# A change to a kernel

A Trainium2 kernel in raw Bass. Each change is traced through the code before it is run; then its result is given, and at the end why.

## The inputs

From the reference program:

~~~python
D_MODEL = 1024
BATCH = 1
SEQ = 512
DEPTH = 2
GRID_W = 64
CTX_LEN = 256
FOUR_GROUPS = 4
FOUR_GC = D_MODEL // 8
FOUR_WIDTH = FOUR_GROUPS * FOUR_GC
NA_HEADS = 8
NA_HEAD_DIM = D_MODEL // 16
NA_WIDTH = NA_HEADS * NA_HEAD_DIM
NA_WIN_ROWS = 8
NA_WIN_COLS = 16
POOL_SIZES = (2, 4, 8, 16)
POOL_GC = D_MODEL // len(POOL_SIZES)
MLP_HIDDEN = 4 * D_MODEL
N_MOD = 6
RMS_EPS = 1e-6
N_EVEN = (DEPTH + 1) // 2
N_ODD = DEPTH // 2
DEPTH_2 = 1
ATTN_HEAD_DIM = 64
ATTN_Q_HEADS = 16
ATTN_KV_HEADS = 2
ATTN_GROUP = ATTN_Q_HEADS // ATTN_KV_HEADS
ATTN_WIDTH = ATTN_Q_HEADS * ATTN_HEAD_DIM
ATTN_KV_WIDTH = ATTN_KV_HEADS * ATTN_HEAD_DIM
WINDOW = 128
ATTN_BLOCK = 128
HGRN_EXPAND = 128
HGRN_HEADS = D_MODEL // HGRN_EXPAND
HGRN_K = HGRN_EXPAND
HGRN_V = D_MODEL // HGRN_HEADS
HGRN_KEY_WIDTH = HGRN_HEADS * HGRN_K
HGRN_WIDTH = HGRN_HEADS * HGRN_V
CHUNK = 64
FFN_HIDDEN = -(-(8 * D_MODEL) // (3 * 256)) * 256
EPS = 1e-6
NEG_INF = -1e30
IN_WIDTH = sum(IN_SPLITS)
def setup_inputs(seed=0):
    out = dict(first_inputs(seed))
    for name, value in second_inputs(seed + 1).items():
        if name != "x":
            out[name + "_2"] = value
    return out
def setup_inputs(seed=0):
    import zlib
    import numpy as np
    out = dict(_drawn_inputs(seed))
    spreads = {}
    factors = {'norm1_g': 5.946,
     'q_norm_g': 8.0,
     'k_norm_g': 8.0,
     'rpb': 8.0,
     'norm_mix_g_2': 4.952,
     'b_in_2': 8.0,
     'attn_sinks_2': 58.927,
     'hgrn_lb_logits_2': 8.0,
     'hgrn_norm_g_2': 8.0,
     'norm_ffn_g_2': 3.247}
    for name, (base, spread) in spreads.items():
        noise = np.random.default_rng([zlib.crc32(name.encode()), seed]).standard_normal(out[name].shape)
        drawn = base * np.exp(spread * noise) if base else spread * noise
        out[name] = __import__('jax').numpy.asarray(drawn.astype(out[name].dtype))
    for name, factor in factors.items():
        out[name] = (out[name] * factor).astype(out[name].dtype)
    return out
~~~

## The kernel

This version passes the check below. Parts that the changes do not touch are left out, as marked.

~~~python
from contextlib import ExitStack
import numpy as np
import concourse.bass as bass
from concourse import mybir
F32 = mybir.dt.float32
F32R = mybir.dt.float32r
ALU = mybir.AluOpType
ACT = mybir.ActivationFunctionType
AX_X = mybir.AxisListType.X
P = 128
D = 1024
KC = D // P
S = 512
L = 256
BC = 256
# ... lines 16 to 18 left out
KB = 1024
# ... lines 20 to 25 left out
FG = 4
# ... lines 27 to 38 left out
PLAIN = {"mlp0": 0, "pool": 1, "mlp1": 2, "mix2": 3, "ffn": 4}
EARLY = {"mlp0": 0, "mlp1": 1, "mix2": 2, "ffn": 3}
COLUMNS = ("ctx", "pool")
# ... lines 42 to 48 stand in the diff
HG_HEADS = 8
def build_program(nc, t):
    es = ExitStack()
    with es:
        def sem(name):
            return es.enter_context(nc.semaphore(name))
        base = 16512
        def at(name, shape, dt, offset):
            return nc.alloc_sbuf_tensor_at(name, shape, dt, offset=base + offset)
        o = 0
        h = at("h", [P, KC, S], F32, o); o += 16 * KB
        uh = at("uh", [P, KC, S], F32R, o); o += 16 * KB
        ul = at("ul", [P, KC, S], F32R, o); o += 16 * KB
        sqx = at("sqx", [P, KC, S], F32, 32 * KB)
        RAW0 = o
# ... lines 64 to 92 left out
        mraw = at("mraw", [P, 2, 2, D], F32, A + 48 * KB)
        tab = at("tab", [P, NH * ROWS, 48], F32, A + 48 * KB)
        tm = at("tm", [P, 2, 2, S], F32, A + 60 * KB)
        cs = at("cs", [P, 2 * P], F32, A + 78 * KB)
# ... lines 97 to 104 stand in the diff
        sq = at("sq", [P, 2, S], F32, A + 80 * KB)
        tt = at("tt", [P, 2, S], F32, A + 84 * KB)
        ysb = at("ysb", [P, 2, 4, P], F32, RAW0 + 12 * KB)
        cw = at("cw", [P, FG, 2 * P], F32, RAW0 + 8 * KB)
        sqs0 = at("sqs0", [P, S], F32, A + 88 * KB)
        sqs1 = at("sqs1", [P, S], F32, A + 72 * KB)
        mask = at("mask", [P, 3, 256], F32, RAW0 + 28 * KB)
        csilb = at("csilb", [P, D], F32, A + 88 * KB)
# ... lines 113 to 123 left out
        prow = at("prow", [P, FG, BC], F32, A + 88 * KB)
        band = at("band", [P, 3, FG, 144], F32, A)
        zt = at("zt", [P, FG, 4, BC], F32, A + 16 * KB)
# ... lines 127 to 162 left out
        bank = [nc.alloc_psum_tensor(f"bank{i}", [P, S], F32) for i in range(8)]
        raw_full = [sem(f"raw_full{i}") for i in range(RAW)]
        split_hi, split_lo = sem("split_hi"), sem("split_lo")
        bank_full = [sem(f"bank_full{i}") for i in range(4)]
        bank_free = [sem(f"bank_free{i}") for i in range(4)]
        c_in, const_in, vec_in, x_in, ctx_in = sem("c_in"), sem("const_in"), sem("vec_in"), [sem(f"x_in{i}") for i in range(2)], sem("ctx_in")
        modf_in = [sem(f"modf_in{i}") for i in range(8)]
        mraw_full = [sem(f"mraw_full{i}") for i in range(2)]
        mdot_done, mcol_ready, crow_full, crow_ready = sem("mdot_done"), sem("mcol_ready"), sem("crow_full"), sem("crow_ready")
        csil_ready, csilp_zero, csilp_ready, c_added, rows_full, rows_copied, mod0_full, mod0_ready, gx_ready = (
            sem("csil_ready"), sem("csilp_zero"), sem("csilp_ready"), sem("c_added"), sem("rows_full"), sem("rows_copied"),
            sem("mod0_full"), sem("mod0_ready"), sem("gx_ready"))
        sq_summed, sq_ready, sq_added, sum_full, root_ready, rstd_ready, rms_full = (
            sem("sq_summed"), sem("sq_ready"), sem("sq_added"), sem("sum_full"), sem("root_ready"), sem("rstd_ready"), sem("rms_full"))
        t_ready, uhi_ready, ulo_ready = sem("t_ready"), sem("uhi_ready"), sem("ulo_ready")
        gain_ready = sem("gain_ready")
        xhi_ready, xlo_ready, rsb_ready, first_done = sem("xhi_ready"), sem("xlo_ready"), sem("rsb_ready"), sem("first_done")
        ccol_full, ccol_ready = sem("ccol_full"), sem("ccol_ready")
        srow_full, srow_ready = sem("srow_full"), sem("srow_ready")
        ctx_full, ctx_free = sem("ctx_full"), sem("ctx_free")
        vwin_in, tab_in, dft_in, w4_in = (
# ... lines 184 to 192 stand in the diff
        pt_full, pt_copied, o_full, o_hi, o_lo = sem("pt_full"), sem("pt_copied"), sem("o_full"), sem("o_hi"), sem("o_lo")
        square_ready, a_hi, a_lo = sem("square_ready"), sem("a_hi"), sem("a_lo")
        prow_full, prow_ready = sem("prow_full"), sem("prow_ready")
        band_in, yp_full, yp_free = sem("band_in"), sem("yp_full"), sem("yp_free")
        b2_in, lb_ready = sem("b2_in"), sem("lb_ready")
        s2_full, smax2, sink_in, p2_exp, p2_recip, p2_norm = (
            sem("s2_full"), sem("smax2"), sem("sink_in"), sem("p2_exp"), sem("p2_recip"), sem("p2_norm"))
        pt2_full, pt2_copied, o2_full, o2_hi, o2_lo = sem("pt2_full"), sem("pt2_copied"), sem("o2_full"), sem("o2_hi"), sem("o2_lo")
        merged_ready, ga_open = sem("merged_ready"), sem("ga_open")
        GB_GATE = (gq0, sg, gq2, gq3)
        hg_in, att_zero = sem("hg_in"), sem("att_zero")
        q_sig, f_sig, k_done, f_lin, f_log = sem("q_sig"), sem("f_sig"), sem("k_done"), sem("f_lin"), sem("f_log")
        cum_ready, diff_ready, ex_done, qd_done, kd_done, qb_done, kr_done = (
            sem("cum_ready"), sem("diff_ready"), sem("ex_done"), sem("qd_done"), sem("kd_done"), sem("qb_done"), sem("kr_done"))
        krt_full, krt_copied, att_full, att_done, upd_full, st_done, oh_full = (
            sem("krt_full"), sem("krt_copied"), sem("att_full"), sem("att_done"), sem("upd_full"), sem("st_done"), sem("oh_full"))
        osq_ready, osum_full, oroot_ready, orstd_ready, on_ready, on_gated, yh_ready = (
            sem("osq_ready"), sem("osum_full"), sem("oroot_ready"), sem("orstd_ready"), sem("on_ready"), sem("on_gated"), sem("yh_ready"))
        y_hi, y_lo, m_hi, m_lo = sem("y_hi"), sem("y_lo"), sem("m_hi"), sem("m_lo")
        gs_ready, gz_ready, zv_ready, z_hi, z_lo, out_ready = (
            sem("gs_ready"), sem("gz_ready"), sem("zv_ready"), sem("z_hi"), sem("z_lo"), sem("out_ready"))
        out_done = sem("out_done")
        S_BANKS = (4, 5, 0)
        def s_bank(i, e):
            return bank[S_BANKS[(2 * i + e) % 3]]
        def table_of(i):
# ... lines 219 to 224 stand in the diff
        def keys2(n):
            return 2 * P if n else P
# ... lines 227 to 233 left out
        def f32(x):
            return x.bitcast(F32)
        def mod(layer, j, k):
            return modc[:, 48 * layer + 8 * j + k:48 * layer + 8 * j + k + 1]
        def place(b, per=0):
# ... lines 239 to 249 left out
        def chunks_of(b, per=0):
            return 2 if not per and FIRST["pool"] <= b < FIRST["pool"] + 4 else KC
        def wait_block(eng, b, q=0, per=0):
            eng.wait_ge(bank_full[bank_of(b, 1)], used(b, q, per) + 1)
# ... lines 254 to 283 left out
        def gain_x(k, e):
            return gm[:, 0:2, :].rearrange("p a k -> p (a k)")[:, 2 * k + e:2 * k + e + 1]
# ... lines 286 to 291 stand in the diff
                return uh, ul
            return (mh, ml) if name in ("mlp1", "mix2") else (ah, al)
# ... lines 294 to 325 left out
        def _(sp):
# ... lines 327 to 331 left out
            def load_mod(m, q=0, per=0):
                if m < 2 and not per:
                    sp.wait_ge(mod0_full, 8)
                else:
                    mod_summed(sp, m - 2, q, per)
                sp.dma_start(mod_part(m), t["w_modr"][count(m, q, per)]).then_inc(mraw_full[m % 2], 16)
# ... lines 338 to 353 left out
            for b in range(8):
                if 4 <= b + 2 <= 8:
                    load(b + 2, t["w_in"][b + 2] if b < 6 else t["w_out"][0])
                if 2 * b < MOD_EARLY:
                    load_mod(2 * b)
                    load_mod(2 * b + 1)
# ... lines 360 to 367 left out
                if b == 5:
# ... lines 369 to 371 left out
                    mod_summed(sp, MOD_EARLY - 1)
                    for c in range(QC):
# ... lines 374 to 384 stand in the diff
            sp.wait_ge(four_full, FG)
            load(9, t["w_out"][1])
            load(10, t["w_out"][2])
            load(11, t["w_out"][3])
            load_mod(12)
            load_mod(13)
            m0 = FIRST["mlp0"]
            after_block = {4: (14,), 5: (15,), 6: (16,), 7: (17,), 8: (18, 19), 9: (20,), 10: (21, 22), 11: (23,), 12: (24,), 13: (25,), 14: (26,), 15: (27,)}
            for n in range(16):
# ... lines 394 to 396 left out
                for m in after_block.get(n, ()):
                    load_mod(m)
            with sp.Fori(2, 4) as q:
                for j in range(8):
                    load(m0 + j, (t["w1_0"] if j < 4 else t["w2_0"])[4 * q + j % 4], q, 8)
                    if j >= 2:
                        load_mod(16 + j - 2, q, 6)
            b0 = FIRST["pool"]
            for g in range(FG):
# ... lines 406 to 448 left out
        def _(act):
            def split(b, q=0, per=0, part=None):
                s = b % RAW
                nk = chunks_of(b, per)
                if part == 1:
                    act.activation(wh[:, b % 2, nk // 2:nk], raw[:, s, nk // 2:nk], ACT.Copy).then_inc(split_hi, 4)
# ... lines 455 to 464 left out
                act.activation(wh[:, slot, c:c + nk], raw[:, s, 0:nk], ACT.Copy).then_inc(split_hi, 4)
# ... lines 466 to 485 left out
            def root(name, n=S):
# ... lines 487 to 489 left out
                act.activation(out, norm_banks(name)[0][:, 0:c], ACT.Sqrt, bias=eps_col, scale=P / D).then_inc(root_ready, 1)
# ... lines 491 to 508 left out
            def rows_out(u):
                act.wait_ge(rows_full, u + 1)
                act.activation(modrow[:, u % 2, :], bank[4 + u % 2][:, 0:2 * P], ACT.Copy).then_inc(rows_copied, 1)
# ... lines 512 to 517 left out
            for k in range(KC):
                act.wait_ge(t_ready, k + 1)
                act.activation(uh[:, k, :], tt[:, k % 2, :], ACT.Identity, bias=mx[:, k, 0, 0:1]).then_inc(uhi_ready, 1)
# ... lines 521 to 543 left out
            for b in range(8):
                if b:
                    split(b + 1)
                if b in (1, 2):
                    act.wait_ge(ctx_full, b)
                    act.activation(vc[:, :, BC * (b - 1):BC * b], bank[3 + b][:].rearrange("p (a n) -> p a n", a=2), ACT.Copy).then_inc(ctx_free, 1)
# ... lines 550 to 552 left out
                for half in range(2):
# ... lines 554 to 560 left out
                    if b < 2:
                        act.wait_ge(bank_full[bi], used(b) + 1)
                        act.activation(vnat[:, 2 * half:2 * half + 2, BC * b:BC * b + BC],
                                       bank[bi][:].rearrange("p (a n) -> p a n", a=2), ACT.Copy).then_inc(bank_free[bi], 1)
                    if b >= 6:
# ... lines 566 to 568 left out
                        act.activation(fT[:, 2 * (b - 6) + half, :], bank[bi][:], ACT.Copy).then_inc(bank_free[bi], 1)
            def y_copy(g):
                act.wait_ge(y_full, g + 1)
# ... lines 572 to 580 stand in the diff
                    act.wait_ge(smax, 2 * i + e + 1)
                    act.activation(x, x, ACT.Exp, scale=-1.0, bias=stat[:, 3 + 10 * (i % 2), e:e + 1],
                                   accum_out=stat[:, 7 + 10 * (i % 2), e:e + 1]).then_inc(p_exp, 1)
            def copy_pt(i):
                if i >= 2:
                    act.wait_ge(o_full, i - 1)
                for e in range(2):
                    act.wait_ge(pt_full, 2 * i + e + 1)
                    act.activation(pT[:, i % 2, e, :], bank[6 + e][:], ACT.Copy).then_inc(pt_copied, 1)
            def o_high(hp):
                act.wait_ge(o_full, 4 * hp + 4)
                act.activation(uh[:, 4 + hp, :].rearrange("p (r w c) -> p w r c", r=ROWS, c=QC),
# ... lines 593 to 599 stand in the diff
                    y_copy(Y_STEP[i])
                if i < len(PAIRS):
                    exp(i)
# ... lines 603 to 608 stand in the diff
                    statistics("mlp0", (2 * (b - 9), 2 * (b - 9) + 1))
            statistics("mlp0", (6,))
            split(FIRST["mlp0"] + 1)
# ... lines 612 to 641 left out
            highs("mlp0", lambda k: mod(0, 3, k), uh)
            mlp(0, "pool")
            b0 = FIRST["pool"]
            def shift_row(i):
                act.wait_ge(prow_full, i + 1)
                act.activation(prow[:, 2 * i:2 * i + 2, :], bank[4 + i][:].rearrange("p (a n) -> p a n", a=2), ACT.Copy).then_inc(prow_ready, 1)
# ... lines 648 to 662 left out
            highs("mlp1", lambda k: mod(1, 3, k), uh)
            mlp(1, "mix2")
            root("mix2")
            highs("mix2", None, uh)
# ... lines 667 to 690 left out
            def copy_pt2(i):
# ... lines 692 to 695 left out
                act.activation(pT2[:, i % 2].rearrange("p (e n) -> p e n", e=2)[:, :, 0:w], bank[6][:].rearrange("p (e n) -> p e n", e=2)[:, :, 0:w], ACT.Copy).then_inc(pt2_copied, 1)
            def o2_high(c):
                act.wait_ge(o2_full, 4 * c + 4)
                act.activation(ah[:, c, :], bank[c % 2][:], ACT.Copy).then_inc(o2_hi, 1)
# ... lines 700 to 745 left out
            def head_turned(n):
# ... lines 747 to 749 left out
                act.activation(krt[:].rearrange("p a n -> p (a n)"), bank[4][:], ACT.Copy).then_inc(krt_copied, 1)
# ... lines 751 to 800 left out
            for k in range(KC):
# ... lines 802 to 804 left out
                act.activation(ah[:, k, :], yh[:, k, :], ACT.Copy).then_inc(y_hi, 1)
# ... lines 806 to 809 left out
            for k in range(KC):
# ... lines 811 to 813 left out
                act.activation(uh[:, k, :], merged[:, k, :], ACT.Copy).then_inc(m_hi, 1)
# ... lines 815 to 848 left out
        def _(pool):
            def split(b, q=0, per=0):
# ... lines 851 to 853 left out
                for k in range(0, nk, 2):
                    pool.tensor_tensor(wl[:, slot, c + k:c + k + 2], raw[:, b % RAW, k:k + 2], f32(wh[:, slot, c + k:c + k + 2]), ALU.subtract).then_inc(split_lo, 8 // nk)
            def add_squares(name, ks, n=S):
                i, sqs = NORM[name], norm_sqs(name)
                for k in ks:
# ... lines 859 to 861 left out
                    if k == 1:
                        if i:
                            pool.wait_ge(sum_full, i)
                        pool.tensor_tensor(sqs[:, 0:n], sq[:, 0, 0:n], sq[:, 1, 0:n], ALU.add).then_inc(sq_added, 1)
                    else:
                        pool.wait_ge(sq_added, added(name) + k - 1)
                        pool.tensor_tensor(sqs[:, 0:n], sqs[:, 0:n], sq[:, k % 2, 0:n], ALU.add).then_inc(sq_added, 1)
            split(0)
            split(1)
            for k in range(1, KC):
# ... lines 872 to 874 left out
                pool.tensor_tensor(sqc[:, k, :], sqc[:, k - 1, :], sqc[:, k, :], ALU.add).then_inc(c_added, 1)
            def fold(g):
                b = 6 + g // 2
                pool.wait_ge(bank_free[bank_of(b, g % 2)], used(b) + 1)
                if g >= 2:
                    pool.wait_ge(y_full, g - 1)
                up, down = fT[:, g, 1:256], fT[:, g, 511:256:-1]
                pool.tensor_copy(ff[:, g % 2, 0, 0:1], fT[:, g, 0:1])
                pool.tensor_tensor(ff[:, g % 2, 0, 1:256], up, down, ALU.add)
                pool.tensor_tensor(ff[:, g % 2, 1, 1:256], up, down, ALU.subtract).then_inc(f_folded, 1)
            def bias_table(t):
# ... lines 886 to 891 left out
                for e in range(2):
                    hd = 2 * hp + e
# ... lines 894 to 899 stand in the diff
            pool.memset(ff[:, :, 1, 0:1], 0.0)
            fold(0)
            pool.wait_ge(ctx_full, 4)
            mod_summed(pool, MOD_EARLY - 1)
# ... lines 904 to 910 left out
            split(8)
            for t in range(2, 3 * len(PAIRS) // 4):
# ... lines 913 to 918 stand in the diff
                    add_squares("mlp0", (2 * (b - 9), 2 * (b - 9) + 1))
            add_squares("mlp0", (6,))
# ... lines 921 to 955 left out
        def _(pe):
# ... lines 957 to 1137 left out
            def channel_tables(i):
                pe.wait_ge(cw_ready, i) if i else pe.wait_ge(w4_in, 32)
# ... lines 1140 to 1144 left out
                last.then_inc(cw_full, 1)
# ... lines 1146 to 1158 left out
            for b in range(2, 8):
# ... lines 1160 to 1169 left out
                product(b, uh, ul, after=beside(b))
            def fourier_y(g):
# ... lines 1172 to 1178 stand in the diff
                        o = 2 * P * part + P * a
                        last = pe.matmul(bank[1][:, o:o + P], ff[:, g % 2, part, P * a:P * a + P], cw[:, g, P * part:P * part + P], start=True, stop=True)
                        if part and not a:
# ... lines 1182 to 1194 stand in the diff
                if i in Y_STEP:
                    fourier_y(Y_STEP[i])
                for part in range(2):
                    if i - 1 - part in Y_STEP:
                        fourier_out(Y_STEP[i - 1 - part], part)
# ... lines 1200 to 1265 left out
            for b in range(8, 12):
                if b == 11:
                    shift_rows(FIRST["mlp0"], 0)
                product(b, uh, ul, ready=(lambda k: pe.wait_ge(o_lo, k - 3) if k >= 4 else pe.wait_ge(four_lo, FG)) if b == 8 else None,
# ... lines 1270 to 1481 left out
            for j in range(4):
                product(FIRST["wout2"] + j, uh, ul, ready=(lambda k: pe.wait_ge(m_lo, k + 1)) if j == 0 else None)
            b0 = FIRST["ffn"]
            first_product("ffn", b0)
            for q in range(2):
                for j in range(1 - q, 12):
                    if j < 8:
                        product(b0 + 12 * q + j, uh, ul, ready=normed("ffn") if not q and j == 1 else None)
                    else:
                        product(b0 + 12 * q + j, ah, al, ready=(lambda k: pe.wait_ge(z_lo, k + 1 + 8 * q)) if j == 8 else None)
            for j in range(10):
                if j < 6:
                    product(b0 + 24 + j, uh, ul)
# ... lines 1495 to 1498 left out
        def _(dve):
# ... lines 1500 to 1508 left out
            def columns_ready(u):
                dve.wait_ge(mod0_full, u + 1)
                b = bmod[:, u:u + 9:8].rearrange("p (e a) -> p e a", a=1)
                dve.tensor_tensor(mx[:, u], bank[4 + u % 2][:, 2 * P:2 * P + 4].rearrange("p (e a) -> p e a", a=2), b.to_broadcast([P, 2, 2]), ALU.add).then_inc(mod0_ready, 1)
                dve.wait_ge(mod0_ready, u + 1)
                out = gm[:, 0:2, :].rearrange("p a k -> p (a k)")[:, 2 * u:2 * u + 2]
                dve.scalar_tensor_tensor(out, mx[:, u, 1], 1.0, vec[:, V_G1 + u:V_G1 + u + 1].to_broadcast([P, 2]), ALU.add, ALU.mult).then_inc(gx_ready, 1)
                dve.wait_ge(gx_ready, u + 1)
            def norm(name, src, gain, shift, hi, lo, n=S):
# ... lines 1518 to 1523 left out
                def low(k):
                    dve.wait_ge(uhi_ready, 8 * i + k + 1)
                    if shift is None:
                        ins = dve.tensor_tensor(lo[:, k, :], tt[:, k % 2, 0:n], f32(hi[:, k, :]), ALU.subtract)
                    else:
                        ins = dve.scalar_tensor_tensor(lo[:, k, :], tt[:, k % 2, 0:n], shift(k), f32(hi[:, k, :]), ALU.add, ALU.subtract)
# ... lines 1530 to 1544 left out
            def plain_lows(name, ks):
                hi, lo = plain(name)
                for k in ks:
                    dve.wait_ge(xhi_ready, 8 * PLAIN[name] + k + 1)
                    dve.scalar_tensor_tensor(lo[:, k, :], h[:, k, :], plain_gain(name, k), f32(hi[:, k, :]), ALU.mult, ALU.subtract).then_inc(xlo_ready, 1)
# ... lines 1550 to 1554 left out
                        dve.wait_ge(rsb_ready, EARLY[name] + 1)
                        dve.wait_ge(ulo_ready, 8 * FULL[name] + 8)
                    dve.tensor_tensor(tt[:, half], bank[bi][:], rsb[:], ALU.mult).then_inc(bank_free[bi], 1)
# ... lines 1558 to 1568 stand in the diff
                    c = c + 2 * per * q
                    out, b = modc[:, bass.ds(c, 2)], bmod[:, bass.ds(c, 2)]
                else:
                    out, b = modc[:, c:c + 2], bmod[:, c:c + 2]
                dve.tensor_tensor(out, col, b, ALU.add).then_inc(mcol_ready, 1)
# ... lines 1574 to 1585 left out
            norm("x", h, lambda k: gain_x(k, 0), lambda k: mx[:, k, 0, 0:1], uh, ul)
# ... lines 1587 to 1600 left out
            for m in range(MOD_EARLY):
                mod_dot(m)
            for b in range(3, 8):
                for half in (-1, 0, 1):
                    if (b, half) in HN_AFTER:
                        hn_scale(HN_AFTER[b, half])
# ... lines 1607 to 1615 stand in the diff
                if i >= 3:
                    dve.wait_ge(pt_full, 2 * (i - 2))
                for e in range(2):
                    dve.wait_ge(tm_ready, 2 * table_of(i) + e + 1)
                    dve.tensor_tensor_reduce(sc[:, i % 3, e, :], s_bank(i, e)[:], tm[:, table_of(i) % 2, e, :], -1.0, 3e38, ALU.add, ALU.min,
# ... lines 1621 to 1628 left out
            def o_low(hp):
                dve.wait_ge(o_hi, hp + 1)
                for w in range(QT):
                    out = by_column(ul[:, 4 + hp, :], QC * w, QC)
                    src = bank[2 + hp % 2][:, P * w:P * w + P].rearrange("p (r c) -> p r c", c=QC)
                    last = dve.tensor_tensor(out, src, by_column(f32(uh[:, 4 + hp, :]), QC * w, QC), ALU.subtract)
                last.then_inc(o_lo, 1)
            for i in range(len(PAIRS) + 1):
                if i < len(PAIRS):
                    row_max(i)
                if i == 0:
                    channel_copy(1)
# ... lines 1641 to 1647 stand in the diff
            def add_to_h(b, m, gate, q=0, per=0):
                bi = bank_of(b, m % 2)
                dve.wait_ge(bank_full[bi], used(b, q, per) + 1)
                if gate is None:
                    ins = dve.tensor_tensor(h[:, m, :], bank[bi][:], h[:, m, :], ALU.add)
# ... lines 1653 to 1660 stand in the diff
                    dve.wait_ge(srow_full, 1)
                    dve.tensor_copy(srow[:], bank[4][:, 0:BC]).then_inc(srow_ready, 1)
                    dve.wait_ge(ccol_full, 1)
# ... lines 1664 to 1671 left out
            def mlp(layer, after):
                b0, n0 = FIRST[f"mlp{layer}"], 32 * layer
                def group(q, last=False, first=False):
                    for j in range(8):
                        if first and j == 0:
                            first_scale(f"mlp{layer}", b0)
                        if first and layer == 0:
                            for m in DOTS0[j]:
                                mod_dot(m)
                        elif layer == 0 and j < 6:
                            mod_dot(16 + j, q, 6)
                        if first and j == 4:
                            dve.wait_ge(mcol_ready, 16)
                        for half in range(2):
# ... lines 1686 to 1700 left out
                            dve.tensor_tensor(al[:, m], v1[:, m % 2], f32(ah[:, m]), ALU.subtract).then_inc(a_lo, 1)
# ... lines 1702 to 1710 left out
            norm("mlp0", h, lambda k: gm[:, 2, k:k + 1], lambda k: mod(0, 3, k), uh, ul)
# ... lines 1712 to 1730 left out
            def pooled(m):
                dve.wait_ge(yp_full, m + 1)
                dve.scalar_tensor_tensor(h[:, m, :], bank[4 + m % 2][:], gm[:, 5, m:m + 1], h[:, m, :], ALU.mult, ALU.add).then_inc(yp_free, 1)
# ... lines 1734 to 1753 left out
            dve.tensor_tensor(lbs[:, 0, :], vec[:, V_LB:V_LB + 8], vec[:, V_LB + 8:V_LB + 16], ALU.subtract).then_inc(lb_ready, 1)
# ... lines 1755 to 1758 left out
            dve.tensor_scalar(lbs[:, 1, :], lbs[:, 0, :], -1.0, 1.0, ALU.mult, ALU.add).then_inc(lb_ready, 1)
# ... lines 1760 to 1763 left out
            dve.tensor_tensor(av[:], bank[bank_of(b, 1)][:].rearrange("p (a n) -> p a n", a=4),
                              bvrow[:].rearrange("p (a n) -> p a n", a=1).to_broadcast([P, 4, P]), ALU.add).then_inc(bank_free[bank_of(b, 1)], 1)
            sinks = vec[:, V_SINK:V_SINK + 16].rearrange("p (e c) -> p c e", e=2)
            def row_max2(i):
# ... lines 1768 to 1775 left out
                for e in range(2):
                    dve.tensor_tensor_reduce(sc2[:, i % 2, e, 0:w], bank[S2_BANKS[i % 2][e]][:, 0:w], wmask[:, min(n, 1), 0:w], -DH ** -0.5,
                                             sc2[:, i % 2, e, w:w + 1], ALU.add, ALU.min, stat[:, 3 + 10 * (i % 2), e:e + 1]).then_inc(smax2, 1)
# ... lines 1779 to 1785 left out
            def o2_low(c):
                dve.wait_ge(o2_hi, c + 1)
                dve.tensor_tensor(al[:, c, :], bank[c % 2][:], f32(ah[:, c, :]), ALU.subtract).then_inc(o2_lo, 1)
            def gate_out(g):
                b, half = FIRST["ga"] + g // 2, g % 2
                dve.wait_ge(bank_full[bank_of(b, half)], used(b) + 1)
                dve.tensor_scalar(merged[:, g, :], bank[7][:], vec[:, V_BGA + g:V_BGA + g + 1], None, ALU.add).then_inc(bank_free[bank_of(b, half)], 1)
# ... lines 1793 to 1810 left out
            def merged_low(k):
                dve.wait_ge(m_hi, k + 1)
                dve.tensor_tensor(ul[:, k, :], merged[:, k, :], f32(uh[:, k, :]), ALU.subtract).then_inc(m_lo, 1)
            def second_branch():
                for j in range(4):
                    for half in range(2):
# ... lines 1817 to 1825 left out
                        dve.tensor_tensor(merged[:, m, :], merged[:, m, :], mt[:, half], ALU.add).then_inc(merged_ready, 1)
# ... lines 1827 to 1850 left out
            def head_q(n):
# ... lines 1852 to 1855 left out
                dve.scalar_tensor_tensor(hq[:, n % 2], bank[bank_of(b, 0)][:], vec[:, V_BHQ + n:V_BHQ + n + 1], sgm[:], ALU.add, ALU.mult).then_inc(bank_free[bank_of(b, 0)], 1)
# ... lines 1857 to 1859 left out
            def head_f(n):
                dve.wait_ge(f_sig, n + 1)
                dve.tensor_scalar(lf[:], lf[:], lbs[:, 1, n:n + 1], lbs[:, 0, n:n + 1], ALU.mult, ALU.add).then_inc(f_lin, 1)
# ... lines 1863 to 1866 left out
            def head_scan(n):
# ... lines 1868 to 1870 left out
                dve.tensor_tensor_scan(cum[:], rmask[:], lf[:], 0.0, ALU.mult, ALU.add).then_inc(cum_ready, 1)
# ... lines 1872 to 1876 left out
                dve.tensor_tensor(ex[:, 0].rearrange("p (j t) -> p j t", t=64), c, c[:, :, 31:32].to_broadcast([P, 8, 64]), ALU.subtract).then_inc(diff_ready, 1)
                dve.tensor_tensor(ex[:, 3].rearrange("p (j t) -> p j t", t=64), c[:, :, 63:64].to_broadcast([P, 8, 64]), c, ALU.subtract).then_inc(diff_ready, 1)
            def head_states(n):
                dve.wait_ge(upd_full, n + 1)
                dve.tensor_copy(st[:, 1, :], bank[6][:, 0:P]).then_inc(st_done, 1)
                for j in range(1, 7):
                    dve.wait_ge(st_done, 7 * n + j)
                    dve.scalar_tensor_tensor(st[:, j + 1, :], st[:, j, :], ex[:, 2, 64 * j + 63:64 * j + 64], bank[6 + j % 2][:, P * (j // 2):P * (j // 2) + P],
                                             ALU.mult, ALU.add).then_inc(st_done, 1)
# ... lines 1886 to 1928 left out
            for k in range(KC):
                dve.wait_ge(y_hi, k + 1)
                dve.tensor_tensor(al[:, k, :], yh[:, k, :], f32(ah[:, k, :]), ALU.subtract).then_inc(y_lo, 1)
# ... lines 1932 to 1942 left out
            def hidden(j, n, m0):
# ... lines 1944 to 1952 left out
                for half in range(2):
# ... lines 1954 to 1959 left out
                    dve.tensor_tensor(al[:, m], gz[:, half], f32(ah[:, m]), ALU.subtract).then_inc(z_lo, 1)
# ... lines 1961 to 1978 left out
def blocks(w, kc=KC):
    rows, cols = w.shape
    return np.ascontiguousarray(w.reshape(rows // P, P, cols // BC, BC).transpose(2, 1, 0, 3))
def by_feature(v):
    v = np.asarray(v).reshape(-1, P)
    return np.ascontiguousarray(v.T)
def layout(i):
    f = np.float32
    t = {}
    t["xT"] = i["x"][0].T.reshape(KC, P, S).transpose(1, 0, 2)
    t["ctxT"] = i["ctx"][0].T.reshape(KC, P, L).transpose(1, 0, 2)
    t["c_cols"] = np.stack([i["c"][0].reshape(KC, P).T, i["c_ctx"].reshape(KC, P).T], axis=2)
    t["w_modf"] = blocks(i["w_mod"][0][:, :2048].reshape(D, 2, KC, P).transpose(0, 2, 1, 3).reshape(D, 2048))
    t["w_modr"] = np.concatenate([i["w_mod"][0][:, 2048:], i["w_mod"][1]], axis=1).T.reshape(MODS, 2, P, D).transpose(0, 2, 1, 3)
    t["b_mod"] = by_feature(i["b_mod"])
    w = i["w_in_even"][0]
    t["w_in"] = np.concatenate([blocks(w[:, n:n + 512]) for n in (1536, 1024, 512, 0)])
    t["w_out"] = blocks(i["w_out_even"][0])
    t["w4"] = i["w_four"][0].transpose(1, 0, 2)
    for l in range(2):
        t[f"w1_{l}"] = blocks(i["w_mlp1"][l])
        t[f"w2_{l}"] = np.concatenate([blocks(i["w_mlp2"][l][D * q:D * q + D]) for q in range(4)])
    pairs = (np.arange(8)[:, None, None] + 8 * np.arange(2)[None, :, None]) * DH + np.arange(DH)
    pairs = pairs.reshape(-1)
    w, b = i["w_in_2"][0], i["b_in_2"][0]
    aq, akv, hq, hf, hi, hg, ga, gb = (slice(x, y) for x, y in zip((0, 1024, 1280, 2304, 3328, 4352, 5376, 6400), (1024, 1280, 2304, 3328, 4352, 5376, 6400, 7424)))
    t["vecs"] = np.concatenate([by_feature(x) for x in (
        i["norm1_g"], i["norm2_g"], np.tile(i["q_norm_g"][0], 2), np.tile(i["k_norm_g"][0], 2), i["norm_mix_g_2"], i["norm_ffn_g_2"],
        i["norm_final_g_2"], i["pool_scale"], i["hgrn_norm_g_2"], b[aq][pairs], b[1024:1152], b[ga], b[gb], b[hq], b[hf], b[hg],
        i["hgrn_lb_logits_2"])] + [np.broadcast_to(i["attn_sinks_2"][0], (P, 16))], axis=1)
    t["bvrow"] = np.broadcast_to(b[1152:1280], (P, P))
    t["bhrow"] = np.broadcast_to(b[hi].reshape(8, P), (P, 8, P))
    t["w_att2"] = np.concatenate([blocks(w[:, aq][:, pairs]), blocks(w[:, akv])])
    t["w_ga"], t["w_gb"] = blocks(w[:, ga]), blocks(w[:, gb])
    t["w_ba"], t["w_bb"] = blocks(i["w_branch_attn_2"][0][pairs]), blocks(i["w_branch_hgrn_2"][0])
    q_, f_, v_, g_ = (w[:, x].reshape(D, 4, 2, P) for x in (hq, hf, hi, hg))
    t["w_hg"] = blocks(np.stack([q_[:, :, 0], f_[:, :, 0], v_[:, :, 0], v_[:, :, 1], q_[:, :, 1], f_[:, :, 1], g_[:, :, 0], g_[:, :, 1]], axis=2).reshape(D, 4 * D))
    t["w_out2"] = blocks(i["w_out_2"][0])
    gate, up = (i[n][0].reshape(D, 11, 1, BC) for n in ("w_ffn_gate_2", "w_ffn_up_2"))
    t["w_gu"] = blocks(np.concatenate([gate, up], axis=2).reshape(D, 22 * BC))
    down = np.zeros((3 * D, D), f)
    down[:2816] = i["w_ffn_down_2"][0]
    t["w_dn"] = np.concatenate([blocks(down[D * g:D * g + D]) for g in range(3)])
    t["w_pool"] = i["w_pool"][0].reshape(4, 2, P, BC).transpose(0, 2, 1, 3)
    r = np.zeros((ROWS, NH, ROWS, 64), f)
    for q in range(ROWS):
        r[q, :, :, 16:16 + 31] = i["rpb"][0][:, 7 - q:15 - q, :]
    t["rpb"] = r.reshape(ROWS, NH * ROWS, 64)
    con = np.zeros((P, C_END), f)
    con[:, C_ID:C_ID + P] = np.eye(P)
# ... lines 2029 to 2033 left out
    for e in range(2):
        con[e::32, C_SEL + e] = 1
# ... lines 2036 to 2045 stand in the diff
    m = np.full((3, QC, WIN), NEG, f)
    for a, w in enumerate((0, 1, 3)):
# ... lines 2048 to 2051 left out
    t["mask"] = np.ascontiguousarray(np.broadcast_to(m.transpose(1, 0, 2)[None, :, :, None, :], (ROWS, QC, 3, ROWS, WIN))).reshape(P, 3, 256)
    full = np.zeros((4, S, S))
# ... lines 2054 to 2058 left out
    band = np.zeros((P, 3, FG, 144), f)
# ... lines 2060 to 2064 left out
    q, k = np.arange(P)[:, None], np.arange(256)[None, :]
    t["wmask"] = np.stack([np.where(k <= q, 0, 8 * NEG), np.where((k > q) & (k <= q + P), 0, 8 * NEG)], axis=1).astype(f)
    a, b = np.arange(P)[:, None], np.arange(P)[None, :]
    upto = (a // 64 == b // 64) & (a <= b)
    t["cmask"] = np.tile(upto, (1, 4)).astype(np.uint32)
    return {k: np.ascontiguousarray(v) for k, v in t.items()}
def kernel(**inputs):
# ... lines 2072 to 2074 left out
    arrays = layout({k: np.asarray(v) for k, v in inputs.items()})
# ... lines 2076 to 2080 left out
    return got.transpose(1, 0, 2).reshape(D, S).T.reshape(1, S, D)
~~~

## The check

Each version is built for the chip and then run in the instruction-level simulator with its race detector on. The run must end, and the outputs must be finite and agree with the reference within bounds. A version can fail by a data race, a semaphore race, a deadlock, NaN or inf, wrong values, a read of memory that it has not written, or a refusal by the build. The simulator fills memory that was never written with NaN and refuses most reads of bytes that still belong to an earlier tile.

## Change 1, to the kernel above

~~~diff
--- before.py
+++ after.py
@@ -42,7 +42,8 @@
 THIRD = {"mlp0": FIRST["mlp0"] + 2, "mlp1": FIRST["mlp1"] + 2, "mix2": FIRST["aq"] + 2, "ffn": FIRST["ffn"] + 2}
 MOD0, MODS = 12, 40
 DOTS0 = ((12,), (13,), (14,), (15,), (16, 17), (18, 19), (20,), (21,))
-MOD_EARLY = 10
+MOD_EARLY, MOD_MID = 6, 10
+DFT_SIN, DFT_COS, DFT_END = 257, (512, 769), 1281
 C_ID, C_ONH, C_ONE, C_EPS, C_EPSQ, C_ONV, C_SEL, C_END = 0, 128, 256, 257, 258, 259, 387, 389
 V_G1, V_G2, V_QG, V_KG, V_MIX, V_FFN, V_FIN, V_PS, V_HG, V_BQ, V_BK, V_BGA, V_BGB, V_BHQ, V_BHF, V_BHG, V_LB, V_SINK, V_END = (
     0, 16, 32, 33, 34, 42, 50, 58, 66, 74, 82, 83, 91, 99, 107, 115, 123, 139, 155)
@@ -97,8 +98,11 @@
         w4 = at("w4", [P, FG, P], F32, A + 76 * KB)
         uch = at("uch", [P, KC, L], F32R, A + 72 * KB)
         ucl = at("ucl", [P, KC, L], F32R, A + 64 * KB)
-        dftc = at("dftc", [P, 2, S], F32, RAW0 + 16 * KB)
-        dfts = at("dfts", [P, 2, S], F32, RAW0 + 20 * KB)
+        mmid0 = at("mmid0", [P, 2, D], F32, RAW0 + 40 * KB)
+        mmid1 = at("mmid1", [P, 2, D], F32, RAW0 + 56 * KB)
+        dft = at("dft", [P, DFT_END], F32, RAW0 + 16 * KB)
+        four = at("four", [P, S], F32, RAW0 + 21 * KB + 512)
+        sine = at("sine", [P, S - DFT_SIN], F32, RAW0 + 31 * KB)
         ff = at("ff", [P, 2, 2, S // 2], F32, RAW0 + 24 * KB)
         sc = at("sc", [P, 3, 2, S], F32, A + 68 * KB)
         pT = at("pT", [P, 2, 2, S], F32, A + 80 * KB)
@@ -184,9 +188,9 @@
             sem("vwin_in"), sem("tab_in"), sem("dft_in"), sem("w4_in"))
         hsq_ready, hsum_full, hroot_ready, hrstd_ready = (
             sem("hsq_ready"), sem("hsum_full"), sem("hroot_ready"), sem("hrstd_ready"))
-        f_folded, cw_full, cw_ready, y_full, y_ready, four_full, four_hi, four_lo = (
+        f_folded, cw_full, cw_ready, y_full, y_ready, four_full, four_hi, four_lo, sine_ready, four_ready = (
             sem("f_folded"), sem("cw_full"), sem("cw_ready"), sem("y_full"), sem("y_ready"),
-            sem("four_full"), sem("four_hi"), sem("four_lo"))
+            sem("four_full"), sem("four_hi"), sem("four_lo"), sem("sine_ready"), sem("four_ready"))
         tm_zero, tm_ready, s_full, smax, p_exp, p_recip, p_norm = (
             sem("tm_zero"), sem("tm_ready"), sem("s_full"), sem("smax"),
             sem("p_exp"), sem("p_recip"), sem("p_norm"))
@@ -219,6 +223,7 @@
             return 3 * (i // 4) + (0, 1, 1, 2)[i % 4]
         def table_last(t):
             return 4 * (t // 3) + (0, 2, 3)[t % 3]
+        DOT_STEP = {2: (6, 0), 3: (6, 1), 6: (7, 0), 7: (7, 1), 10: (8, 0), 11: (8, 1), 14: (9, 0), 15: (9, 1)}
         Y_STEP = {1: 0, 5: 1, 9: 2, 13: 3}
         S2_BANKS = [(4, 5), (2, 3)]
         ITEMS2 = [(c, n) for c in range(KC) for n in range(4)]
@@ -286,6 +291,8 @@
         def mod_summed(eng, m, q=0, per=0):
             eng.wait_ge(mdot_done, 2 * (m + 1) + 2 * per * q if per else 2 * (m + 1))
         def mod_part(m):
+            if MOD_EARLY <= m < MOD_MID:
+                return (mmid0, mmid1)[m % 2][:]
             return mraw[:, m % 2]
         def plain(name):
             if name == "pool":
@@ -374,11 +381,13 @@
                         sp.dma_start(tab[c::QC], t["rpb"][:, :, QC - 1 - c:QC - 1 - c + 48]).then_inc(tab_in, 16)
             sp.wait_ge(split_hi, lows(6))
             sp.wait_ge(split_lo, lows(6))
-            sp.dma_start(dftc[:], t["dftc"]).then_inc(dft_in, 16)
-            sp.dma_start(dfts[:], t["dfts"]).then_inc(dft_in, 16)
+            sp.dma_start(dft[:], t["dft"]).then_inc(dft_in, 16)
             sp.wait_ge(split_hi, lows(7))
             sp.wait_ge(split_lo, lows(7))
             sp.dma_start(mask[:], t["mask"]).then_inc(tab_in, 16)
+            wait_block(sp, 7)
+            for m in range(MOD_EARLY, MOD_MID):
+                load_mod(m)
             sp.wait_ge(smax, 2 * len(PAIRS))
             load_mod(10)
             load_mod(11)
@@ -572,9 +581,14 @@
                 if g >= 2:
                     act.wait_ge(four_full, g - 1)
                 act.activation(ysb[:, g % 2], bank[1][:].rearrange("p (a n) -> p a n", a=4), ACT.Copy).then_inc(y_ready, 1)
+            def sine_copy(g):
+                act.wait_ge(four_full, g + 1)
+                if g:
+                    act.wait_ge(four_ready, g)
+                act.activation(sine[:], bank[1][:, DFT_SIN:S], ACT.Copy).then_inc(sine_ready, 1)
             def four_high(g):
-                act.wait_ge(four_full, g + 1)
-                act.activation(uh[:, g, :], bank[1][:], ACT.Copy).then_inc(four_hi, 1)
+                act.wait_ge(four_ready, g + 1)
+                act.activation(uh[:, g, :], four[:], ACT.Copy).then_inc(four_hi, 1)
             def exp(i):
                 for e in range(2):
                     x = sc[:, i % 3, e, :]
@@ -593,7 +607,9 @@
                                bank[2 + hp % 2][:].rearrange("p (w r c) -> p w r c", r=ROWS, c=QC), ACT.Copy).then_inc(o_hi, 1)
             for i in range(len(PAIRS) + 2):
                 if i - 3 in Y_STEP:
-                    four_high(Y_STEP[i - 3])
+                    sine_copy(Y_STEP[i - 3])
+                if i - 4 in Y_STEP:
+                    four_high(Y_STEP[i - 4])
                 if i >= 2:
                     copy_pt(i - 2)
                 if i in Y_STEP:
@@ -603,6 +619,7 @@
                 if i >= 7 and i % 4 == 3:
                     o_high(i // 4 - 1)
             o_high(3)
+            mod_summed(act, MOD_MID - 1)
             for b in range(8, 12):
                 split(b + 1)
                 if b > 8:
@@ -894,6 +911,9 @@
                     pool.tensor_tensor(tm[:, t % 2, e, 0:256].rearrange("p (j c) -> p j c", c=WIN),
                                        tab[:, ROWS * hd:ROWS * hd + ROWS, TOFF[w]:TOFF[w] + WIN],
                                        mask[:, TMASK[w], :].rearrange("p (j c) -> p j c", c=WIN), ALU.add).then_inc(tm_ready, 1)
+            def four_low(g):
+                pool.wait_ge(four_hi, g + 1)
+                pool.tensor_tensor(ul[:, g, :], four[:], f32(uh[:, g, :]), ALU.subtract).then_inc(four_lo, 1)
             for b in range(2, 8):
                 split(b)
             pool.wait_ge(split_lo, lows(7))
@@ -913,6 +933,9 @@
                 bias_table(t)
                 if t in (4, 7):
                     fold(2 + (t - 4) // 3)
+                if t in (5, 8, 11):
+                    four_low((t - 5) // 3)
+            four_low(3)
             for b in range(8, 12):
                 split(b + 1)
                 if b > 8:
@@ -1172,7 +1195,7 @@
                 if g == 0:
                     pe.wait_ge(cw_ready, 2)
                 else:
-                    pe.wait_ge(four_lo, g)
+                    pe.wait_ge(four_ready, g)
                 pe.wait_ge(f_folded, g + 1)
                 for part in range(2):
                     for a in range(2):
@@ -1182,13 +1205,16 @@
                             pe.matmul(bank[1][0:1, o:o + P], fT[:, g, 256:257], cw[:, g, 0:P], start=True, stop=True)
                 last.then_inc(y_full, 1)
             def fourier_out(g, part):
+                y, cosine = ysb[:, g % 2], bank[1][:, 0:DFT_SIN]
                 if part == 0:
-                    pe.wait_ge(dft_in, 32)
+                    pe.wait_ge(dft_in, 16)
                     pe.wait_ge(y_ready, g + 1)
-                for a in (2 * part, 2 * part + 1):
-                    last = pe.matmul(bank[1][:], ysb[:, g % 2, a, :], (dftc, dfts)[part][:, a % 2, :], start=(a == 0), stop=(a == 3))
-                if part:
-                    last.then_inc(four_full, 1)
+                    pe.matmul(cosine, y[:, 2, :], dft[:, 0:DFT_SIN], start=True, stop=False)
+                    pe.matmul(cosine, y[:, 0, :], dft[:, DFT_COS[0]:DFT_COS[0] + DFT_SIN], start=False, stop=False)
+                else:
+                    pe.matmul(cosine, y[:, 1, :], dft[:, DFT_COS[1]:DFT_COS[1] + DFT_SIN], start=False, stop=True)
+                    pe.matmul(bank[1][:, DFT_SIN:S], y[:, 2, :], dft[:, DFT_SIN:S], start=True, stop=False)
+                    pe.matmul(bank[1][:, DFT_SIN:S], y[:, 3, :], dft[:, DFT_COS[1] + DFT_SIN:DFT_END], start=False, stop=True).then_inc(four_full, 1)
             def fourier_step(i):
                 if i == 0:
                     channel_tables(1)
@@ -1558,11 +1584,13 @@
             def gain_of(n, scale, g):
                 dve.scalar_tensor_tensor(gm[:, n, :], scale, 1.0, g, ALU.add, ALU.mult).then_inc(gain_ready, 1)
                 dve.wait_ge(gain_ready, n - 1)
-            def mod_dot(m, q=0, per=0):
+            def mod_dot(m, q=0, per=0, halves=(0, 1)):
                 part, col = mod_part(m), mdot[:, m % 2]
                 dve.wait_ge(mraw_full[m % 2], 16 * (m // 2 + 1) + 8 * per * q if per else 16 * (m // 2 + 1))
-                for a in range(2):
+                for a in halves:
                     dve.tensor_tensor_reduce(part[:, a], part[:, a], csilb[:], 1.0, 0.0, ALU.mult, ALU.add, col[:, a:a + 1]).then_inc(mdot_done, 1)
+                if 1 not in halves:
+                    return
                 mod_summed(dve, m, q, per)
                 c = 16 + 2 * m
                 if per:
@@ -1607,9 +1635,14 @@
             def channel_copy(a):
                 dve.wait_ge(cw_full, a + 1)
                 dve.tensor_copy(cw[:, 2 * a:2 * a + 2, :].rearrange("p a n -> p (a n)"), bank[1][:]).then_inc(cw_ready, 1)
-            def four_low(g):
-                dve.wait_ge(four_hi, g + 1)
-                dve.tensor_tensor(ul[:, g, :], bank[1][:], f32(uh[:, g, :]), ALU.subtract).then_inc(four_lo, 1)
+            def four_out(g):
+                dve.wait_ge(sine_ready, g + 1)
+                if g:
+                    dve.wait_ge(four_lo, g)
+                cosine = bank[1][:, 0:DFT_SIN]
+                dve.tensor_tensor(four[:, 1:256], cosine[:, 1:256], sine[:], ALU.add)
+                dve.tensor_tensor(four[:, 257:512], bank[1][:, 255:0:-1], sine[:, ::-1], ALU.subtract)
+                dve.tensor_copy(four[:, 0:257:256], cosine[:, 0:257:256]).then_inc(four_ready, 1)
             channel_copy(0)
             def row_max(i):
                 dve.wait_ge(s_full, i + 1)
@@ -1641,7 +1674,10 @@
                 if i >= 1:
                     normalise(i - 1)
                 if i - 3 in Y_STEP:
-                    four_low(Y_STEP[i - 3])
+                    four_out(Y_STEP[i - 3])
+                if i in DOT_STEP:
+                    m, half = DOT_STEP[i]
+                    mod_dot(m, halves=(half,))
                 if i >= 8 and i % 4 == 0:
                     o_low(i // 4 - 2)
             o_low(3)
@@ -1653,8 +1689,8 @@
                 else:
                     ins = dve.scalar_tensor_tensor(h[:, m, :], bank[bi][:], gate, h[:, m, :], ALU.mult, ALU.add)
                 ins.then_inc(bank_free[bi], 1)
-            mod_dot(MOD_EARLY)
-            mod_dot(MOD_EARLY + 1)
+            mod_dot(MOD_MID)
+            mod_dot(MOD_MID + 1)
             dve.wait_ge(mcol_ready, MOD0)
             for b in range(8, 12):
                 if b == 11:
@@ -2036,10 +2072,10 @@
     t["consts"] = con
     n = np.arange(S)
     ang = 2 * np.pi * (np.outer(n, n) % S) / S
-    up, down = np.cos(ang[:S // 2]), -np.sin(ang[:S // 2])
-    down[0] = np.cos(ang[S // 2])
-    t["dftc"] = up.astype(f).reshape(2, P, S).transpose(1, 0, 2)
-    t["dfts"] = down.astype(f).reshape(2, P, S).transpose(1, 0, 2)
+    cos, sin = np.cos(ang)[:S // 2 + 1, :S // 2 + 1], -np.sin(ang)[:S // 2, 1:S // 2]
+    nyq = np.zeros((P, S // 2 + 1))
+    nyq[0] = cos[S // 2]
+    t["dft"] = np.concatenate([nyq, sin[:P], cos[:P], cos[P:2 * P], sin[P:]], axis=1).astype(f)
     n = np.arange(P)
     ang = 2 * np.pi * (np.outer(n, n) % P) / P
     t["cs"] = (np.concatenate([np.cos(ang), np.sin(ang)], axis=1) / 256).astype(f)
~~~

### Trace

1. The diff in order.
 - Constants: `MOD_EARLY` goes 10 to 6, `MOD_MID` is 10, and the `DFT_*` offsets are new.
 - SBUF: `dftc`/`dfts` become one `dft` at RAW0+16 KB. New buffers are `four` at +21.5 KB, `sine` at +31 KB, `mmid0` at +40 KB and `mmid1` at +56 KB.
 - Semaphores: `sine_ready` and `four_ready`.
 - `DOT_STEP`; `mod_part` sends mods 6 to 9 to `mmid`.
 - sp: one `dft` load, then `wait_block(sp, 7)` and four mod loads.
 - act: `sine_copy`, `four_high` reading `four`, and a `mod_summed` before `split(9)`.
 - pool: `four_low` moves here.
 - pe: `fourier_y` waits `four_ready`; `fourier_out` makes half a spectrum in bank 1.
 - dve: half-wise `mod_dot`, and `four_out`.
 - Host: the `dft` layout.

2. Sizes. `dft` is 1281*4 = 5124 bytes, so it ends at offset 21508. `four` starts at 22016 and takes 2048, ending at 24064. `ff` fills 24 to 28 KB and `mask` 28 to 31 KB. `sine` is 1020 bytes and ends below 32 KB. These names do not overlap each other.

3. What else lives there? The declaration of `raw` is left out, but the printed lines fix its slots. `split` uses `s = b % RAW` with `raw[:, s]` of KC*BC*4 = 8 KB. The b loop loads 4 onward at `b + 2`, so four blocks are preloaded. The `dft` load waits `lows(6)` for bytes from 16 KB, and the mask load waits `lows(7)` for bytes from 28 KB. That fits slot 2 = 16 to 24 KB and slot 3 = 24 to 32 KB, with RAW = 4. Hence `four` lies in slot 2 and `sine` in slot 3.

4. Are `mmid0`/`mmid1` free? After 32 KB of raw, the offsets 40 and 56 KB match slot 1 of `wh` and of `wl`. Block 7 is the last odd block before the loads, and `wait_block(sp, 7)` waits for its second bank, after the matmuls that read both. The next writer is `split(9)`. act now has `mod_summed(act, MOD_MID - 1)`, mdot_done >= 20, before it; pool's low half reads act's high half. Those bytes are covered as far as the lines show.

5. Mod loads: can they deadlock? `load_mod(6)` and `(7)` need mdot_done 12 and 14 minus 2, that is 10 and 12, both met early. `load_mod(8)` needs 14, given at DVE i=3; `(9)` needs 16, given at i=7. Dot 8 starts at i=10 and dot 9 at i=14, each after its load. `halves=(0,)` returns after one increment, and the second call supplies the other before `mod_summed`. Total 20 after i=15, and mcol_ready reaches 12 after dots 10 and 11. No cycle here.

6. Transform arithmetic. Columns are nyq 0..256, sin[:P] 257..511, cos[:P] 512..768, cos[P:] 769..1025, sin[P:] 1026..1280, total 1281. Matmul slices use 0, 512, 769, 257 and 1026 with widths 257 or 255, matching. y slot 2 row 0 holds element 256 of the folded input, which meets `nyq[0]` while sin row 0 is zero. `four[:, 257:512]` takes cosine columns 255 down to 1 minus reversed sine: correct by symmetry. The two-element copy fills columns 0 and 256.

7. Bank 1 flags. The sine group's `start=True` clears the bits of the whole bank on the quadrants written, as the Trainium skill's PSUM page states. The cosine group has already ended with `stop=True`, and its data stays. `fourier_y(g)` waits `four_ready`, which follows act's read through `sine_ready` and DVE's own reads. Each `four_out` instruction has at most one PSUM input, and pool's `four_low` now reads only SBUF.

8. Does moving `four_low` to pool stall? It runs at t=5, 8, 11 and after the loop. `four_low(0)` needs four_hi 1, from act i=5 after DVE i=4; table 6 is first used by pair 8. `four_out(1)` at DVE i=8 needs four_lo 1, which precedes table 6. At t=8 the low of group 1 needs DVE i=8 and act i=9; the next table serves pair 12. The same spacing holds at t=11. That order progresses.

9. Reuse of `four` within the groups: DVE waits `four_lo, g` before rewriting, and pool's read follows act's read through `four_hi`. `sine` is rewritten after `four_ready, g`. The remaining question is the final reuse by raw loads.

10. sp's tail is unchanged: `sp.wait_ge(four_full, FG)`, then `load(9)`, `load(10)`, `load(11)`. Slot 1 holds `cw` and `ysb` (8 to 16 KB), whose last PE reads precede four_full = 4. Slot 2 holds `dft`, also finished, but it now also holds `four`. Slot 3 holds `sine`.

11. Last group: `Y_STEP[13] = 3`, so `fourier_out(3, 1)` at PE step 15 raises four_full to 4. Only then does act's `sine_copy(3)` at i=16 (`four_full, g + 1` = 4) write `sine`. DVE's `four_out(3)` at i=16 then writes `four`, act's `four_high(3)` at i=17 reads it, and pool's `four_low(3)` reads it after that. The same four_full = 4 releases sp.

12. Do sp's earlier waits help? `smax` at 32 comes from `row_max(15)` at DVE i=15. `load_mod(10)` and `(11)` need mdot_done 18 and 20, the latter at DVE i=15, before `four_out(3)` at i=16. Neither orders sp after i=16. The body of `load` is left out; slot 2's former raw readers are split 6 and slot 3's are split 7, both finished long before. Nothing printed makes sp wait for `four_ready`, `four_hi` or `four_lo` at 4.

13. So `load(10)` writes 16 to 24 KB while `four` at 21.5 to 23.5 KB is written by DVE and read by act and pool for group 3. `load(11)` writes over `sine` likewise. The old code read bank 1 in these steps, so four_full was enough then. PE's later `four_lo, FG` wait protects the product, not these bytes.

14. Weighing: layout, transform, mod loads and pool order close. The unordered pair is `load(10)`/`load(11)` against group 3's use of `four` and `sine`, present on every run because four_full = 4 precedes that use. Wrong weights or wrong Fourier rows could follow, but the race detector should meet the overlap first. The forecast is a data race in SBUF.

Verdict before the run: it fails with a data race (chance of passing: 7 in 100).

### Result

The version failed with a data race.

~~~text
RaceCondition: Single-core race (core 0)
WRITE(raw_53) without proper synchronization with prior op READ(four_90) which is Pool instruction #90, but this WRITE is only synchronized with Pool instructions through #89. The current op is SDMA packets on HWDGE queue of SP (qSPDynamicHW) engines 0,1,2,3,4,5,6,7,8,9,10,11,12,13,14,15 (#89 on engine 0).
Prior Instruction I-3044 :  PL TensorTensor wait:S[four_hi]>=3 out=[dt.float32r@ul_51_set+1024:[[4096, 128], [1, 512]]] in=[dt.float32@four_90_set:[[512, 128], [1, 512]], dt.float32@uh_50_set+1024:[[4096, 128], [1, 512]]] op=AluOpType.subtract  update:S[four_lo]++1
Current Instruction I-284 :  SP DMACopy wait:S[split_lo]>=28 out=[dt.float32@raw_53_set+4096:[[8192, 128], [1, 2048]]] in=[dt.float32@in_w_out_set+524288:[[2048, 128], [1, 2048]]] queue=qSPDynamicHW mode=Copy oob_is_err=True cce_op=AluOpType.bypass single_packet=False ant_dge_precooked=True  update:S[raw_full2]+=16
~~~

## Trying a fix

Step 13 found it: the write is `load(10)` at raw element 4096, slot 2, from `t["w_out"][2]`. The prior read, with `four_hi` >= 3, is already group 2's `four_low(2)`. SP needs `four_lo` at FG, which also closes `load(11)` over `sine`.

~~~diff
--- before.py
+++ after.py
@@ -392,5 +392,5 @@
             load_mod(10)
             load_mod(11)
-            sp.wait_ge(four_full, FG)
+            sp.wait_ge(four_lo, FG)
             load(9, t["w_out"][1])
             load(10, t["w_out"][2])
~~~

The fourth `four_lo` follows pool's last read of `four`, and through `four_hi`, `four_ready` and `sine_ready` it also follows act's reads, DVE's reads of `sine` and four_full = 4. Pool reaches `four_low(3)` before `split(9)`, so SP waits on nothing that needs `load(9)`, and no cycle appears. A second fault hidden behind this one, likely in the left-out lines around the middle mod loads, remains the main risk. Chance of passing: 88 in 100.

The patched version passed the check.

The pass confirms that `four_lo` at FG orders `load(10)` and `load(11)` after the buffers' last uses, with no deadlock; the patched version was not run on a chip. The fault is cured with more order than needed: `load(9)` fills slot 1, for which `four_full` at FG was enough, so its overlap with group 3's last Fourier steps is given up. No second fault showed in the check.

## Why change 1 failed

A DMA that refills reused SBUF bytes must be ordered, directly or through other waits, after every engine's earlier use of them; the rule comes from the code and the check's report. In the passing kernel `four_high` and `four_low` read bank 1, and slot 2 held `dftc`/`dfts`, whose PE reads `four_full` covered. The Trainium skill's architecture page calls unsynchronised access to the same memory a real hazard, so a chip could get wrong rows or weights (not run).

The trace in hindsight. The forecast was right. Steps 10 to 13 decided it: the buffers lie in slots that the tail refills, and four_full = 4 does not cover their last use. Step 14 is false in "The unordered pair is `load(10)`/`load(11)` against group 3's use": `load(10)` is unordered with group 2's Pool read as well, and that is the pair reported. The group 3 pair stands in the code, though the message does not name it. Recounts agree: `dft` 5124 bytes, mdot_done 10, 12, 14, 16, 18 and 20, table 6 for pair 8, PE step 15 for four_full = 4. The slot map of step 3 was inferred with `raw` left out; the reported offset bears it out for slot 2. The patched version, which differs in one wait, settles the doubts on mod loads, transform and Pool order within the check.

To carry over. When a buffer is placed in SBUF bytes that a later DMA refills, check that the DMA is ordered, directly or through other waits, after the buffer's last use on every engine. A signal that its producer's input is ready does not give that order.
